# A change to a kernel

A Trainium2 kernel in raw Bass. Each change is traced through the code before it is run; then its result is given, and at the end why.

## The inputs

From the reference program:

~~~python
D_MODEL = 1024
BATCH = 1
SEQ = 512
DEPTH = 4
CHUNK = 64
N_META = 16
N_MIXERS = 4
EPS = 1e-6
NEG_INF = -1e30
ROPE_BASE = 10000.0
Q_BLOCK = 128
MLA_HEADS = 8
MLA_NOPE = 128
MLA_ROPE = 64
MLA_V = 128
MLA_QK = MLA_NOPE + MLA_ROPE
MLA_Q_LORA = 384
MLA_KV_LORA = 256
HGRN_EXPAND = 128
HGRN_HEADS = D_MODEL // HGRN_EXPAND
HGRN_DK = HGRN_EXPAND
HGRN_DV = D_MODEL // HGRN_HEADS
HGRN_CHUNK = 16
S5_GROUP = 16
S5_GROUPS = D_MODEL // S5_GROUP
S5_STATE = 64
S5_DT_MIN = 1e-3
S5_DT_MAX = 1e-1
RET_HEADS = 4
RET_DK = D_MODEL // RET_HEADS
RET_DV = 2 * RET_DK
FFN_HIDDEN = 2816
CONV_WIDTH = 3
N_MLA_L = (DEPTH + 3) // 4
N_HGRN_L = (DEPTH + 2) // 4
N_S5_L = (DEPTH + 1) // 4
N_RET_L = DEPTH // 4
kernel_name = "chunk_causal_hybrid_trunk"
F32 = jnp.float32
~~~

The reference program's inputs, by name, type and shape:

~~~text
x: float32 [1, 512, 1024]
meta_tokens: float32 [16, 1024]
norm_mix_g: float32 [4, 1024]
norm_ffn_g: float32 [4, 1024]
mla_w_down: float32 [1, 1024, 704]
mla_cq_norm_g: float32 [1, 384]
mla_ckv_norm_g: float32 [1, 256]
mla_w_uq: float32 [1, 384, 1536]
mla_w_ukv: float32 [1, 256, 2048]
mla_q_head_g: float32 [1, 192]
mla_k_head_g: float32 [1, 192]
mla_w_o: float32 [1, 1024, 1024]
hgrn_w_in: float32 [1, 1024, 4096]
hgrn_lb_logits: float32 [4, 1024]
hgrn_o_norm_g: float32 [1, 128]
hgrn_w_o: float32 [1, 1024, 1024]
s5_lam_re: float32 [1, 64, 64]
s5_lam_im: float32 [1, 64, 64]
s5_log_dt: float32 [1, 64]
s5_b_re: float32 [1, 64, 64, 16]
s5_b_im: float32 [1, 64, 64, 16]
s5_c_re: float32 [1, 64, 16, 64]
s5_c_im: float32 [1, 64, 16, 64]
s5_d: float32 [1, 1024]
s5_w_glu: float32 [1, 1024, 2048]
ret_w_in: float32 [1, 1024, 6144]
ret_gn_g: float32 [1, 2048]
ret_w_o: float32 [1, 2048, 1024]
ffn_w_up: float32 [4, 1024, 5632]
ffn_conv_w: float32 [4, 3, 5632]
ffn_conv_b: float32 [4, 5632]
ffn_w_down: float32 [4, 2816, 1024]
~~~

## The kernel

This version passes the check below. Parts that the changes do not touch are left out, as marked.

~~~python
from contextlib import ExitStack
import concourse.bass as bass
from concourse import mybir
F32 = mybir.dt.float32
F32R = mybir.dt.float32r
ALU = mybir.AluOpType
ACT = mybir.ActivationFunctionType
AX = mybir.AxisListType
P = 128
D = 1024
DT = D // P
SEQ, META = 512, 16
T = SEQ + META
HALF = T // 2
# ... lines 15 to 18 left out
RING = 4
AHEAD = 3
QB = SEQ // P
QUARTER = T // 4
SUMS = 848
NEWTON = ["bits", "y0", "a0", "b0", "y1", "a1", "b1", "y2", "a2", "b2"]
RSQRT = ["mean"] + NEWTON + ["root"]
LAST = "root"
HEADS = 8
NOPE, ROPE, VDIM = 128, 64, 128
# ... lines 29 to 31 left out
KT = FFN // P
# ... lines 33 to 42 left out
class Order:
    def __init__(self, sem, names, start=0):
        self.sem, self.names, self.start = sem, list(names), start
        self.index = {n: k for k, n in enumerate(self.names)}
        assert len(self.index) == len(self.names)
        self.at = 0
    def one(self, name):
        assert self.names[self.at] == name, (self.names[self.at], name)
        self.at = (self.at + 1) % len(self.names)
        return 1
    def step(self, name):
        self.one(name)
        return self.sem
    def done(self, name, round_=0):
        return round_ * len(self.names) + (self.start + self.index[name] + 1)
def plan(stages):
    units = {"mla": 30, "hgrn": 40, "s5": 2 * DT, "ret": 16 * RH, "ffn": 2 * KT + 3 * DT}
    tiles = {"mla": MLA_TILES, "hgrn": HGRN_TILES, "s5": S5_TILES, "ret": RET_TILES, "ffn": 2 * KT + DT}
    at, u, g = [], 0, 4
# ... lines 62 to 67 left out
def trunk(nc, a, stages):
    at, n_units = plan(stages)
# ... lines 70 to 73 left out
    with ctx:
        def sem(name):
            return ctx.enter_context(nc.semaphore(name))
        place = [nc.sbuf_base + (-nc.sbuf_base) % 32]
        def sb(name, shape, dt=F32, at=None):
# ... lines 79 to 82 left out
            if at is None:
                at = place[0]
# ... lines 85 to 96 left out
        ub = sb("ub", [P, 2, T + 2])
# ... lines 98 to 112 left out
        unit_done = sem("unit_done")
        tile_free = sem("tile_free")
# ... lines 115 to 130 left out
        def tile(g):
            return ps[:, g % 4, :, 0:HALF]
# ... lines 133 to 136 left out
        def load_unit(sp, u0, i=0, per=0):
# ... lines 138 to 141 left out
        def round_unit(act, u0, i=0, per=0):
# ... lines 143 to 149 left out
        def split_unit(pool, u0, i=0, per=0):
# ... lines 151 to 156 left out
        def project(pe, out, slot, b0, x, start, stop, inc=None, before={}):
            n = len(x)
            for k in range(n):
                if k in before:
                    pe.wait_ge(*before[k])
                for p, (w, v) in enumerate(((0, 0), (0, 1), (1, 0))):
                    for q in range(2):
                        mm = pe.matmul(out[:, q], wr[:, slot, w, b0 + k], x[k][v][:, q * HALF:(q + 1) * HALF],
                                       start=start and k == 0 and p == 0, stop=stop and k == n - 1 and p == 2)
            if inc is not None:
                mm.then_inc(inc, 1)
        def split_tiles(t, ks):
            return [(t[:, k, 0], t[:, k, 1]) for k in ks]
        def sums_pe(pe, g, col, srcs):
            for j, (src, rows) in enumerate(srcs):
                for q in range(4):
                    mm = pe.matmul(flat(g)[32 * q:32 * q + 32, col:col + QUARTER], ones[0:rows, 0:32],
                                   src[0:rows, q * QUARTER:(q + 1) * QUARTER],
                                   start=j == 0, stop=j == len(srcs) - 1, tile_position=(0, 32 * q))
            return mm
        def spread_pe(pe, g, root):
            for q in range(4):
                c = (q % 2) * QUARTER
                mm = pe.matmul(tile(g)[:, q // 2, c:c + QUARTER], pick[:, q:q + 1].broadcast_to([P, P]), root,
# ... lines 181 to 185 left out
            def one(name, ins, wait=True):
                ins.then_inc(o.sem, o.one((pre, name)))
                if wait:
                    dve.wait_ge(o.sem, o.done((pre, name), r))
# ... lines 190 to 405 left out
        def mla(n, u0, g0):
# ... lines 407 to 412 left out
            krot, sqkr, tab, misc = (work[:, k] for k in (6, 7, 8, 9))
# ... lines 414 to 427 left out
            P_SEQ = ["qn", "qr", "kn", "vv", "sum", "spreadq", "spreadk"]
            A_SEQ = [("S", 0), ("S", 1), ("T", 0), ("S", 2), ("O", 0), ("T", 1), ("S", 3), ("T", 2), ("S", 4),
                     ("O", 1), ("T", 3), ("O", 2), ("T", 4), ("O", 3), ("O", 4)]
            X_SEQ = [("S", 0), ("S", 1), "qn", ("T", 0), ("S", 2), "qr", ("O", 0), "kn", ("T", 1), ("S", 3),
# ... lines 432 to 440 left out
            l_dve = Order(sem("mla_l_dve"), [(k, s) for k in range(2) for s in RSQRT] +
# ... lines 442 to 445 left out
            p_dve = Order(sem("mla_p_dve"), ["up", "down", "turned", "vt", "vtm"] +
                          [("f", s) for s in ["mean0"] + NEWTON + ["root"]] +
                          ["qr", "kn", "kr"])
            p_act = Order(sem("mla_p_act"), ["sqqn", "sqqr", "sqkn"])
            p_pe = Order(sem("mla_p_pe"), ["qn", "kn", "sum", "spreadq", "spreadk"])
            a_dve = Order(sem("mla_a_dve"), [x for k, b in A_SEQ for x in
                                             {"S": ([("mask", b)] if b < QB else []) + [("max", b), ("bias", b)],
                                              "T": [], "O": []}[k] + ([("prob", b)] if k == "S" else [])])
            a_act = Order(sem("mla_a_act"), [({"S": "exp", "T": "copy", "O": "hi"}[k], b) for k, b in A_SEQ
                                             if (k, b) != ("T", QB)])
            a_pe = Order(sem("mla_a_pe"), A_SEQ)
# ... lines 457 to 480 left out
            def pe_(pe):
# ... lines 482 to 486 left out
                for k, (a0, a1, _) in enumerate(groups):
# ... lines 488 to 490 left out
                    sums_pe(pe, g, SUMS, [(lsq[t], P) for t in range(a0, a1)]).then_inc(l_pe.sem, l_pe.one(f"sum{k}"))
# ... lines 492 to 496 left out
                def proj(s, j, h0, i, g):
# ... lines 498 to 509 left out
                    elif s == "sum":
# ... lines 511 to 514 left out
                        pe.wait_ge(p_act.sem, p_act.done("sqkn", h0) + i * 2 * len(p_act.names))
                        sums_pe(pe, g, SUM_Q, [(sqn, P), (sqr, ROPE)])
                        sums_pe(pe, g, SUM_K, [(sqk, P), (sqkr, ROPE)]).then_inc(p_pe.sem, p_pe.one("sum"))
                    else:
                        k = int(s == "spreadk")
                        pe.wait_ge(p_dve.sem, p_dve.done(("f", LAST), h0) + i * 2 * len(p_dve.names))
                        spread_pe(pe, g, roots[:, k * QUARTER:(k + 1) * QUARTER]).then_inc(p_pe.sem, p_pe.one(s))
                def attend(s, j, h0, i, g):
                    k, b = s
                    pe.wait_ge(tile_free, g - 3 + i * W2)
                    R, K = rows(b), keys(b)
                    q0 = META + b * P if b < QB else 0
                    if k == "S":
                        pe.wait_ge(p_dve.sem, p_dve.done("kr", h0) + i * 2 * len(p_dve.names))
                        for c0, c1 in ((0, min(K, 512)), (512, K)):
                            if c0 < c1:
                                pe.matmul(flat(g)[0:R, c0:c1], qn[j][:, q0:q0 + R], kn[j][:, c0:c1], start=True, stop=False)
                                mm = pe.matmul(flat(g)[0:R, c0:c1], qr[j][0:ROPE, q0:q0 + R], kr[j][0:ROPE, c0:c1],
                                               start=False, stop=True)
                    elif k == "T":
# ... lines 535 to 538 left out
                        if b < QB:
                            mm = pe.transpose(flat(g)[0:META, 512:512 + R], prob[b % 2][0:R, 0:META], ident[0:R, 0:R])
                        else:
                            mm = pe.matmul(flat(g)[:, 512:512 + R], prob[b % 2][0:R, 0:P], ident[0:R, 0:R],
                                           start=True, stop=True)
                    else:
                        pe.wait_ge(p_dve.sem, p_dve.done("vtm", h0) + i * 2 * len(p_dve.names))
# ... lines 546 to 549 left out
                        mm = pe.matmul(flat(g)[:, 0:R], vt[j][0:META, 512:512 + P], pt[b % 2][0:META, 512:512 + R],
                                       start=b == QB, stop=True)
                    mm.then_inc(a_pe.sem, a_pe.one(s))
# ... lines 553 to 562 left out
            def dve_(dve):
                norm_dve(dve, n, g0)
                for t in range(6):
                    g = g0 + 1 + t
                    dve.wait_ge(unit_done, u0 + t + 1)
                    dve.tensor_tensor(halves(lat[t]), tile(g), halves(rstd[:]), ALU.mult).then_inc(tile_free, 1)
                dve.wait_ge(consts_in, 32)
                for k, (a0, a1, width) in enumerate(groups):
                    dve.wait_ge(l_pe.sem, l_pe.done(f"sum{k}"))
                    mean_rsqrt(dve, g0 + 7 + k, [SUMS], width, lroots[k], scratch, l_dve, k)
# ... lines 573 to 586 left out
                def proj(s, j, h0, i, g):
                    D2 = len(p_dve.names) * 2
                    if s == "qn" or s == "kn":
# ... lines 590 to 592 left out
                        dve.wait_ge(p_act.sem, p_act.done(a_, h0) + i * 2 * len(p_act.names))
                        dve.tensor_scalar(halves(dst), tile(g), par[:, col:col + 1], None, ALU.mult).then_inc(tile_free, 1)
                    elif s == "qr":
                        dve.wait_ge(p_act.sem, p_act.done("sqqr", h0) + i * 2 * len(p_act.names))
# ... lines 597 to 599 left out
                    elif s == "vv":
                        dve.wait_ge(unit_done, uH + 2 * h0 + 2 + i * 4)
                        dve.tensor_copy(halves(vfm), tile(g)).then_inc(tile_free, 1)
                    elif s == "sum":
                        dve.wait_ge(p_pe.sem, p_pe.done("sum", h0) + i * 2 * len(p_pe.names))
                        dve.tensor_copy(vt[j][:, 0:512], flat(g)[:, 0:512]).then_inc(p_dve.sem, p_dve.one("vt"))
                        dve.tensor_copy(vt[j][0:META, 512:512 + P], flat(g)[0:META, 512:512 + P])\
                           .then_inc(p_dve.sem, p_dve.one("vtm"))
# ... lines 608 to 623 left out
                def attend(s, j, h0, i, g):
                    k, b = s
                    R, K = rows(b), keys(b)
                    A2 = 2 * len(a_dve.names)
                    if k == "S":
                        st = stat[0:R, 8 * b:8 * b + 4]
                        dve.wait_ge(a_pe.sem, a_pe.done(s, h0) + i * 2 * len(a_pe.names))
                        if b < QB:
                            dve.memset(flat(g)[0:64, K - 64:K], NEG).then_inc(a_dve.sem, a_dve.one(("mask", b)))
                            dve.wait_ge(a_dve.sem, a_dve.done(("mask", b), h0) + i * A2)
                        dve.reduce_max(st[:, 0:1], flat(g)[0:R, 0:K], AX.X).then_inc(a_dve.sem, a_dve.one(("max", b)))
                        dve.wait_ge(a_dve.sem, a_dve.done(("max", b), h0) + i * A2)
                        dve.tensor_scalar(st[:, 1:2], st[:, 0:1], -SCALE, None, ALU.mult)\
                           .then_inc(a_dve.sem, a_dve.one(("bias", b)))
                        dve.wait_ge(a_act.sem, a_act.done(("exp", b), h0) + i * 2 * len(a_act.names))
                        dve.reciprocal(st[:, 3:4], st[:, 2:3]).then_inc(tile_free, 1)
                        dve.wait_ge(tile_free, g + 1 + i * W2)
                        dve.tensor_scalar(prob[b % 2][0:R, 0:K], prob[b % 2][0:R, 0:K], st[:, 3:4], None, ALU.mult)\
                           .then_inc(a_dve.sem, a_dve.one(("prob", b)))
                    elif k == "T":
                        dve.wait_ge(a_pe.sem, a_pe.done(s, h0) + i * 2 * len(a_pe.names))
                        if b < QB:
                            dve.wait_ge(a_act.sem, a_act.done(("copy", b), h0) + i * 2 * len(a_act.names))
                        dve.tensor_copy(pt[b % 2][0:META, 512:512 + R], flat(g)[0:META, 512:512 + R]).then_inc(tile_free, 1)
                    else:
                        q0 = META + b * P if b < QB else 0
                        dve.wait_ge(a_act.sem, a_act.done(("hi", b), h0) + i * 2 * len(a_act.names))
# ... lines 651 to 661 left out
            def act_(act):
# ... lines 663 to 677 left out
                def proj(s, j, h0, i, g):
                    u = uH + 2 * h0
                    A2 = 2 * len(p_act.names)
                    if s == "qn":
                        round_unit(act, u + AHEAD, i, 4)
                        act.wait_ge(p_pe.sem, p_pe.done(s, h0) + i * 2 * len(p_pe.names))
                        act.activation(halves(sqn), tile(g), ACT.Square).then_inc(p_act.sem, p_act.one("sqqn"))
                    elif s == "qr":
                        act.wait_ge(unit_done, u + 1 + i * 4)
                        act.activation(sqr[0:ROPE].rearrange("p (a b) -> p a b", a=2), tile(g)[0:ROPE], ACT.Square)\
                            .then_inc(p_act.sem, p_act.one("sqqr"))
                    elif s == "kn":
                        round_unit(act, u + 1 + AHEAD, i, 4)
                        act.wait_ge(p_pe.sem, p_pe.done(s, h0) + i * 2 * len(p_pe.names))
                        act.activation(halves(sqk), tile(g), ACT.Square).then_inc(p_act.sem, p_act.one("sqkn"))
                def attend(s, j, h0, i, g):
                    k, b = s
                    R, K = rows(b), keys(b)
                    if k == "S":
                        st = stat[0:R, 8 * b:8 * b + 4]
                        act.wait_ge(a_dve.sem, a_dve.done(("bias", b), h0) + i * 2 * len(a_dve.names))
                        act.wait_ge(a_pe.sem, PROB_READ(b, h0) + i * 2 * len(a_pe.names))
                        act.activation(prob[b % 2][0:R, 0:K], flat(g)[0:R, 0:K], ACT.Exp, bias=st[:, 1:2], scale=SCALE,
                                       accum_out=st[:, 2:3]).then_inc(a_act.sem, a_act.one(("exp", b)))
                    elif k == "T" and b < QB:
                        act.wait_ge(a_pe.sem, a_pe.done(s, h0) + i * 2 * len(a_pe.names))
                        act.activation(pt[b % 2][:, 0:P * (b + 1)], flat(g)[:, 0:P * (b + 1)], ACT.Copy)\
                            .then_inc(a_act.sem, a_act.one(("copy", b)))
                    elif k == "O":
                        q0 = META + b * P if b < QB else 0
                        act.wait_ge(a_pe.sem, a_pe.done(s, h0) + i * 2 * len(a_pe.names))
                        hi = hid[:, bass.ds(h0 + 2 * i, 1), 0, q0:q0 + R].rearrange("p a b -> p (a b)")
                        act.activation(hi, flat(g)[:, 0:R], ACT.Copy).then_inc(a_act.sem, a_act.one(("hi", b)))
                walk(None, proj, attend, act)
                out_act(act, n + 1, uO)
            def PROB_READ(b, h0):
                if b < 2:
                    v = a_pe.done(("T", b + 2 if b else 4), h0 - 1)
                    return max(v, 1)
                return a_pe.done(("T", b - 2), h0)
# ... lines 718 to 728 left out
        def hgrn(n, u0, g0):
            C, NC = 16, T // 16
            names = ("q16", "kinv", "kt16", "q32", "k32", "q64", "k64", "q128", "k128", "vfm", "gate", "qraw", "sigq",
                     "fg", "kk", "G", "E", "Ei", "Et", "graw", "sigg", "o", "sqo", "ms", "fac", "masks")
            b_ = {x: work[:, k] for k, x in enumerate(names)}
            vt = work[:, 26:28].rearrange("p a b -> p (a b)")
            kt = scr[:, 0:2].rearrange("p a b -> p (a b)")
# ... lines 736 to 754 stand in the diff
                    head = s.rstrip("'") if isinstance(s, str) else s
                    out.append((head, isinstance(s, str) and s.endswith("'"), g))
                    g += head not in NO_TILE
                return out, g
            prologue, gX = numbered(P_SEQ, g0 + 1)
            body, gX1 = numbered(X_SEQ, gX)
            PER = gX1 - gX
            assert PER % 4 == 0
            epilogue, gO = numbered(A_SEQ, gX + PER * (HEADS - 1))
# ... lines 764 to 769 stand in the diff
                with eng.Fori(0, HEADS - 1) as i:
                    for s, next_, g in body:
                        if next_:
                            project_(s, 1, i, g)
                        else:
                            attend(s, 0, i, g)
                for s, _, g in epilogue:
                    attend(s, HEADS - 1, 0, g)
            consts_in = sem("hgrn_consts")
# ... lines 779 to 792 stand in the diff
                first_tiles_pe(pe, n, u0, g0)
                x = split_tiles(xs, range(DT))
                def proj(s, r, i, g):
                    if s in NO_TILE or s in ("f", "q") and r == 0:
# ... lines 797 to 809 stand in the diff
                    if s == "VK":
                        pe.wait_ge(p_dve.sem, p_dve.done("k128", r + i))
                        pe.wait_ge(p_act.sem, p_act.done("k128m", r + i))
                        for b in range(QB):
                            c = slice(META + b * P, META + (b + 1) * P)
                            pe.transpose(f[:, b * P:(b + 1) * P], b_["vfm"][:, c], ident[:])
                        for b in range(QB):
                            c = slice(META + b * P, META + (b + 1) * P)
                            mm = pe.transpose(f[:, 512 + b * P:512 + (b + 1) * P], b_["k128"][:, c], ident[:])
                    elif s == "M":
                        pe.transpose(f[0:META, 0:P], b_["vfm"][:, 0:META], ident[:])
                        pe.transpose(f[0:META, P:2 * P], b_["k128"][:, 0:META], ident[:])
                        mm = pe.matmul(f[0:META, 256:256 + META], b_["kinv"][:, 0:META], b_["q16"][:, 0:META],
                                       start=True, stop=True)
                    elif s == "OM":
                        pe.wait_ge(tile_free, g_of("M", g) + 1 + i * PER)
                        pe.matmul(f[:, 0:META], vt[0:META, 512:640], at_[1][0:META, 0:META], start=True, stop=True)
                        mm = pe.matmul(f[:, 512:640], kt[0:META, 512:640], vt[0:META, 512:640], start=True, stop=True)
                    elif s == "N":
                        pe.wait_ge(a_dve.sem, a_dve.done(("f", LAST), r + i))
                        mm = spread_pe(pe, g, root)
                    elif s[0] == "S":
                        b = s[1]
                        c = slice(META + b * P, META + (b + 1) * P)
                        for lv, (k_, q_) in enumerate((("kinv", "q16"), ("kt16", "q16"), ("k32", "q32"), ("k64", "q64"))):
                            mm = pe.matmul(f[:, lv * P:(lv + 1) * P], b_[k_][:, c], b_[q_][:, c], start=True, stop=True)
                        if b < QB - 1:
                            pe.wait_ge(tile_free, g_of("VK", g) + 1 + i * PER)
                            mm = pe.matmul(f[:, 512:640], kt[:, b * P:(b + 1) * P], vt[:, b * P:(b + 1) * P],
                                           start=True, stop=True)
                    else:
# ... lines 841 to 852 stand in the diff
                out_pe(pe, uO, gO, split_tiles(hid, range(HEADS)))
            def g_of(s, g):
                seq = epilogue if g >= gX + PER * (HEADS - 1) else body
                return [x for t, next_, x in seq if t == s and not next_][0]
            def dve_(dve):
                dve.wait_ge(consts_in, 48)
# ... lines 859 to 884 left out
                def proj(s, r, i, g):
                    R = r + i
                    if s in UNIT_OF:
                        dst = {"f": "fg", "q": "qraw", "i": "vfm", "g": "graw"}[s]
                        dve.wait_ge(unit_done, u0 + 4 * r + UNIT_OF[s] + 1 + i * 4)
                        dve.tensor_tensor(halves(b_[dst]), tile(g), halves(rstd[:]), ALU.mult).then_inc(tile_free, 1)
                    elif s == "e1":
                        dve.wait_ge(p_act.sem, p_act.done("sigf", R))
# ... lines 893 to 897 left out
                    elif s == "e2":
                        dve.wait_ge(p_act.sem, p_act.done("ln", R))
                        dve.tensor_tensor_scan(b_["G"], scan_mask, b_["fg"], 0.0, ALU.mult, ALU.add)\
                           .then_inc(p_dve.sem, p_dve.one("G"))
                        dve.wait_ge(p_dve.sem, p_dve.done("G", R))
                        Gv = b_["G"].rearrange("p (a b) -> p a b", b=C)
# ... lines 904 to 910 stand in the diff
                        tt(b_["kinv"], b_["kk"], b_["Ei"], ALU.mult, "kinv")
                        tt(b_["kt16"], b_["kk"], b_["Et"], ALU.mult, "kt16")
                    elif s == "e5":
                        dve.wait_ge(p_act.sem, p_act.done("sigg", R))
                        tt(b_["gate"], b_["graw"], b_["sigg"], ALU.mult, "gate")
                        dve.wait_ge(p_dve.sem, p_dve.done("gate", R))
                    elif s == "e4":
                        dve.tensor_copy(d16, b_["E"].rearrange("p (a b) -> p a b", b=C)[:, :, C - 1])\
# ... lines 919 to 922 left out
                        for name, src, dst in (("d32", dd[0], d32), ("d64", dd[1], d64), ("d128", dd[2], d128)):
                            tt(dst, src[:, :, 0], src[:, :, 1], ALU.mult, name)
                            dve.wait_ge(p_dve.sem, p_dve.done(name, R))
                        for lv, (w, src, dst) in enumerate(((16, ("q16", "kt16"), ("q32", "k32")),
                                                            (32, ("q32", "k32"), ("q64", "k64")),
                                                            (64, ("q64", "k64"), ("q128", "k128")))):
                            nb = SEQ // (2 * w)
                            if lv:
                                dve.wait_ge(p_act.sem, p_act.done(src[1], R))
# ... lines 932 to 936 left out
                def attend(s, r, i, g):
                    R = r + i
                    f = flat(g)
                    if s == "VK":
                        dve.wait_ge(a_act.sem, a_act.done("vt", R))
                        dve.tensor_copy(kt[:, 0:512], f[:, 512:1024]).then_inc(tile_free, 1)
                    elif s == "M":
                        dve.wait_ge(a_pe.sem, a_pe.done(s, R))
                        dve.tensor_copy(vt[0:META, 512:640], f[0:META, 0:P]).then_inc(a_dve.sem, a_dve.one("vtm"))
                        dve.tensor_copy(kt[0:META, 512:640], f[0:META, P:2 * P]).then_inc(a_dve.sem, a_dve.one("ktm"))
                        dve.tensor_tensor(at_[1][0:META, 0:META], f[0:META, 256:256 + META], b_["masks"][0:META, 0:META],
                                          ALU.mult).then_inc(tile_free, 1)
# ... lines 949 to 955 stand in the diff
                        mean_rsqrt(dve, gq, [SUMS], P, root, b_["sqo"], a_dve, "f", R, free=gq + 1 + i * PER)
                    elif s == "N":
                        dve.wait_ge(a_pe.sem, a_pe.done(s, R))
                        dve.scalar_tensor_tensor(halves(b_["o"]), halves(b_["o"]), g_o, tile(g), ALU.mult, ALU.mult)\
                           .then_inc(tile_free, 1)
                        dve.wait_ge(tile_free, g + 1 + i * PER)
                    elif s == "F":
                        dve.wait_ge(a_pool.sem, a_pool.done("lo", R) - 1)
                        tt(b_["fac"], b_["o"], b_["gate"], ALU.mult, "gated", a_dve)
                        dve.wait_ge(a_dve.sem, a_dve.done("gated", R))
                    elif s[0] == "S":
                        b = s[1]
                        dve.wait_ge(a_pe.sem, a_pe.done(s, R))
                        if b:
                            dve.wait_ge(a_dve.sem, a_dve.done(("at", b - 1), R))
# ... lines 971 to 978 stand in the diff
                        dve.tensor_reduce(at_[b % 2], mk.rearrange("p (l t) -> p t l", t=P), AX.X, ALU.add)\
                           .then_inc(a_dve.sem, a_dve.one(("at", b)))
                    else:
# ... lines 982 to 990 stand in the diff
                        else:
                            out.then_inc(a_dve.sem, a_dve.one("o3"))
                walk(dve, proj, attend)
                out_dve(dve, n + 1, uO, gO)
            def act_(act):
# ... lines 996 to 998 left out
                act.dma_start(misc[:, 336:372], a["hgrn_par"]).then_inc(consts_in, 16)
                act.wait_ge(c_dve.sem, c_dve.done("sub3"))
                act.activation(le, lg, ACT.Exp).then_inc(c_act.sem, c_act.one("exp"))
                def f(out, x, func, name, o=p_act, **kw):
# ... lines 1003 to 1005 left out
                def proj(s, r, i, g):
                    R = r + i
                    if s in UNIT_OF:
                        round_unit(act, u0 + 4 * r + UNIT_OF[s] + AHEAD, i, 4)
                    if s in ("f", "q", "g"):
                        act.wait_ge(tile_free, g + 1 + i * PER)
                        src = {"f": "fg", "q": "qraw", "g": "graw"}[s]
                        dst = {"f": "fg", "q": "sigq", "g": "sigg"}[s]
                        f(b_[dst], b_[src], ACT.Sigmoid, "sig" + s)
                    elif s == "e1":
                        act.wait_ge(p_dve.sem, p_dve.done("k", R))
                        f(b_["fg"], b_["fg"], ACT.Ln, "ln")
                    elif s == "e2":
                        act.wait_ge(p_dve.sem, p_dve.done("tail", R))
                        f(b_["E"], b_["G"], ACT.Exp, "E")
                        f(b_["Ei"], b_["G"], ACT.Exp, "Ei", scale=-1.0)
                        f(b_["Et"], b_["Et"], ACT.Exp, "Et")
                    elif s == "e4":
                        act.wait_ge(p_dve.sem, p_dve.done("kt16", R))
                        for w, src, dst in ((16, ("q16", "kt16"), ("q32", "k32")), (32, ("q32", "k32"), ("q64", "k64")),
                                            (64, ("q64", "k64"), ("q128", "k128"))):
                            if w > 16:
                                act.wait_ge(p_dve.sem, p_dve.done(src[1], R))
                                act.wait_ge(p_act.sem, p_act.done(src[1], R))
                            f(v(dst[0], w)[:, :, 0], v(src[0], w)[:, :, 0], ACT.Copy, dst[0])
                            f(v(dst[1], w)[:, :, 1], v(src[1], w)[:, :, 1], ACT.Copy, dst[1])
                        f(b_["k128"][:, 0:META], b_["kt16"][:, 0:META], ACT.Copy, "k128m")
                def attend(s, r, i, g):
                    R = r + i
# ... lines 1035 to 1041 stand in the diff
                        act.wait_ge(a_dve.sem, a_dve.done("gated", R))
                        hi = hid[:, bass.ds(R, 1), 0].rearrange("p a b -> p (a b)")
                        f(hi, b_["fac"], ACT.Copy, "hi", a_act)
                walk(act, proj, attend)
                out_act(act, n + 1, uO)
            def pool_(pool):
                pool.sem_inc(a_pool.sem, 1)
                def proj(s, r, i, g):
                    if s in UNIT_OF:
                        split_unit(pool, u0 + 4 * r + UNIT_OF[s] + AHEAD, i, 4)
                def attend(s, r, i, g):
                    if s == "F":
                        pool.wait_ge(a_act.sem, a_act.done("hi", r + i))
# ... lines 1055 to 1061 left out
        def s5(n, u0, g0):
# ... lines 1063 to 1065 left out
            NC = T // C
            Q = 4
# ... lines 1068 to 1073 left out
            U = [take(T) for _ in range(2)]
            R = [take(T).rearrange("p (q n) -> p q n", q=Q) for _ in range(2)]
            b_in, c_in = (take(2 * NPAIR * 16).rearrange("p (c a s) -> p c a s", c=2, s=16) for _ in range(2))
            FT = take(2 * Q * P).rearrange("p (c q s) -> p c q s", c=2, q=Q)
            Fp = take(2 * Q * C * 32).rearrange("p (c q m s) -> p c q m s", c=2, q=Q, m=C)
            EP = [take(2 * Q * (C + 1) * 32).rearrange("p (c q m s) -> p c q m s", c=2, q=Q, m=C + 1) for _ in range(2)]
            KT = [take(Q * P).rearrange("p (q s) -> p q s", q=Q) for _ in range(2)]
            gel = take(T)
            half_a, half_b = (take(2 * Q * (C + 1) * 16) for _ in range(2))
            own_a, own_b = (take(2 * Q * C * 16) for _ in range(2))
# ... lines 1084 to 1086 left out
            S = [spare[:, (12 + 2 * k) * T:(14 + 2 * k) * T] for k in range(2)]
# ... lines 1088 to 1091 left out
            V = ps[:, pair_v:pair_v + 2].rearrange("p a b c -> p (a b) c")
            ft_bank, k_bank = ps[:, pair_f, 0], ps[:, pair_f, 1]
            Y = ps[:, g0 % 4]
            lre, lim, ldt, mag, zre, zim, sn, cs, ang, sh, dt, are, kk, rr, pp, t0 = (
                ub[:, 0, 2 + NPAIR * k:2 + NPAIR * (k + 1)] for k in range(16))
            mag4 = sn
            def table(row, k, count):
                return ub[:, row, 2 + NPAIR * k:2 + NPAIR * (k + count)].rearrange("p (m a) -> p m a", a=NPAIR)
            t1 = ub[:, 1, 2:2 + NPAIR]
# ... lines 1101 to 1111 left out
            SETUP = [("dt", x) for x in EXP] + ["x"] + [("mag", x) for x in EXP] + \
# ... lines 1113 to 1115 left out
                [(f"sq{k}", x) for k in range(2) for x in ("a", "b", "s", "c")] + \
# ... lines 1117 to 1123 left out
            prep = Order(sem("s5_prep"), ["ea0", "ea1", "eb0", "eb1", "e0", "e1"])
# ... lines 1125 to 1133 left out
            def pe_(pe):
# ... lines 1135 to 1138 left out
                def transposes(t, c):
# ... lines 1140 to 1143 left out
                    for q in range(Q):
                        mm = pe.transpose(ft_bank[:, q * P:(q + 1) * P], Fp[:, c, q].rearrange("p m s -> p (m s)"), ident[:])
                    mm.then_inc(ft_pe, 1)
                def lags(t):
                    pe.wait_ge(prep.sem, prep.done("e1", t))
# ... lines 1149 to 1152 left out
                    for q in range(Q):
# ... lines 1154 to 1157 left out
                        mm = pe.matmul(k_bank[0:32, q * P:q * P + 32], ident[:, 0:32], skip[:, Q * t + q],
                                       start=False, stop=True, tile_position=(0, 0))
                    mm.then_inc(k_pe, 1)
                def inputs(t):
# ... lines 1162 to 1164 left out
                    for q in range(Q):
                        pe.wait_ge(u_copied, 16 * t + 4 * (q + 1))
                        for c in range(2):
                            mm = pe.matmul(V[:, q, c * NC:(c + 1) * NC], FT[:, c, q], U[t % 2][:, q * NC:(q + 1) * NC],
                                           start=True, stop=True)
                    mm.then_inc(v_pe, 1)
                def outputs(t):
# ... lines 1172 to 1175 left out
                    for i in range(C):
                        col = (i % 2) * NC
                        for x in range(3):
                            for q in range(Q):
                                rows = slice(32 * q, 32 * q + 32)
                                if x == 0:
                                    mm = pe.matmul(Y[rows, i // 2, col:col + NC], KT[t % 2][:, q, 32 * i:32 * i + 32],
                                                   U[t % 2][:, q * NC:(q + 1) * NC], start=True, stop=False,
                                                   tile_position=(0, 32 * q))
                                else:
                                    at_ = (x - 1) * T + q * NC
                                    mm = pe.matmul(Y[rows, i // 2, col + 1:col + NC], EP[t % 2][:, x - 1, q, i + 1],
                                                   S[t % 2][:, at_:at_ + NC - 1], start=False, stop=x == 2,
                                                   tile_position=(0, 32 * q))
                    mm.then_inc(y_pe, 1)
# ... lines 1191 to 1200 left out
                for m in range(2 * DT):
                    pe.wait_ge(lo_ready, u0 + m + 1)
                    pe.wait_ge(tile_free, gO + m - 3)
                    project(pe, tile(gO + m), (u0 + m) % RING, 0, split_tiles(hid, range(DT)), True, True, unit_done,
# ... lines 1205 to 1295 left out
            def setup_turns(dve, m):
                for lv, k in SHARE.get(m, ()):
                    N, at_ = (1 << lv, 1 << lv) if lv < 7 else (NC - P, P)
# ... lines 1299 to 1330 left out
            def dve_(dve):
                norm_dve(dve, n, g0, scr[:, 0, 32:])
                dve.wait_ge(consts_in, 48)
                def one(o, name, ins):
                    ins.then_inc(o.sem, o.one(name))
# ... lines 1336 to 1395 left out
                for m in range(DT):
                    val, gate = gO + 2 * m, gO + 2 * m + 1
                    gated = work[:, 10]
# ... lines 1399 to 1401 left out
                    dve.tensor_tensor(halves(gated), tile(val), halves(work[:, 8 + m % 2]), ALU.mult).then_inc(tile_free, 1)
# ... lines 1403 to 1494 left out
        def ret(n, u0, g0):
# ... lines 1496 to 1506 left out
            st = [st_[:, s:s + SEQ - b * P] for b, s in enumerate(starts)]
# ... lines 1508 to 1514 left out
            HEAD = ["VA", "VB", "VM", "SM", "S01", "S23", "q0'", "q1'", "O0", "O1", "O2", "O3", "k0'", "k1'", "MEAN",
                    "v0'", "v1'", "v2'", "VAR", "v3'", "g0'", "g1'", "g2'", "g3'"]
            ALONE = [s for s in HEAD if s[-1] != "'"]
            PER = len(HEAD) + DT
# ... lines 1519 to 1550 left out
            p_act = Order(sem("ret_p_act"), [f"silu{t}" for t in range(4)])
            a_pe = Order(sem("ret_a_pe"), ALONE + ["SPREAD"])
            a_act = Order(sem("ret_a_act"), ["VA", "VB"] + [f"sq{t}" for t in range(4)] +
# ... lines 1554 to 1559 left out
            def pe_(pe):
# ... lines 1561 to 1573 left out
                def attend(s, r, i, g, seq):
# ... lines 1575 to 1577 left out
                    if s in ("VA", "VB"):
                        for b in range(2):
                            blk = b + 2 * (s == "VB")
                            for t in range(4):
                                mm = pe.transpose(f[:, b * 512 + t * P:b * 512 + (t + 1) * P],
                                                  vfm[t][:, META + blk * P:META + (blk + 1) * P], ident[:])
                    elif s == "VM":
                        for t in range(4):
                            mm = pe.transpose(f[0:META, t * P:(t + 1) * P], vfm[t][:, 0:META], ident[:])
                    elif s == "SM":
                        pe.wait_ge(p_dve.sem, p_dve.done("k2", R))
                        for c, q0, q1 in ((0, META, T), (512, 0, META)):
                            for t in range(2):
                                mm = pe.matmul(f[0:META, c:c + q1 - q0], krot[t][:, 0:META], qrot[t][:, q0:q1],
                                               start=t == 0, stop=t == 1)
                    elif s[0] == "S":
                        for j in range(2):
                            b = int(s[1 + j])
                            k0 = META + b * P
                            for t in range(2):
                                mm = pe.matmul(f[:, j * 512:j * 512 + T - k0], krot[t][:, k0:k0 + P], qrot[t][:, k0:T],
                                               start=t == 0, stop=t == 1)
                    elif s[0] == "O":
# ... lines 1601 to 1606 left out
                        for b in range(QB):
                            mm = pe.matmul(f[:, b * P:SEQ], vtok[:, b, d], st[b], start=False, stop=b == QB - 1)
                    elif s == "MEAN":
                        pe.wait_ge(a_dve.sem, a_dve.done("s2", R))
                        for q in range(2):
                            mm = pe.matmul(tile(g)[:, q], ones[:], fac[:, q * HALF:(q + 1) * HALF], start=True, stop=True)
                    else:
                        pe.wait_ge(a_dve.sem, a_dve.done("v2", R))
                        mm = sums_pe(pe, g, SUMS, [(scr[:, 0], P)])
# ... lines 1616 to 1626 left out
            def g_of(s, g, seq):
                return g - (seq.index("O0") - seq.index(s))
            def dve_(dve):
                norm_dve(dve, n, g0)
                def one(order, name, ins):
                    ins.then_inc(order.sem, order.one(name))
# ... lines 1633 to 1695 left out
                def squares(R):
                    for k in range(3):
                        dve.wait_ge(a_act.sem, a_act.done(f"sq{k + 1}", R))
                        one(a_dve, f"v{k}", dve.tensor_tensor(scr[:, 0], scr[:, 0], scr[:, k + 1], ALU.add))
                        dve.wait_ge(a_dve.sem, a_dve.done(f"v{k}", R))
# ... lines 1701 to 1928 left out
def _s5_arrays(z):
    import numpy as np
    G, NPAIR, K = D // 16, D // 32, 16
# ... lines 1932 to 1971 left out
def _blocks(w):
    import numpy as np
    K, M = w.shape
# ... lines 1975 to 2033 left out
~~~

## The check

Each version is built for the chip and then run in the instruction-level simulator with its race detector on. The run must end, and the outputs must be finite and agree with the reference within bounds. A version can fail by a data race, a semaphore race, a deadlock, NaN or inf, wrong values, a read of memory that it has not written, or a refusal by the build. The simulator fills memory that was never written with NaN and refuses most reads of bytes that still belong to an earlier tile.

## Change 1, to the kernel above

~~~diff
--- before.py
+++ after.py
@@ -736,19 +736,18 @@
             mk = scr[:, 2, 0:512]
             misc = scr[:, 3]
             at_ = [misc[:, 0:128], ub[:, 1, 2:130]]
-            state = misc[:, 128:256]
-            us = [ub[:, 1, 130:258], ub[:, 1, 258:386]]
+            state = [misc[:, 128:256]] + [b_["ms"][:, QUARTER + k * P:QUARTER + (k + 1) * P] for k in range(QB - 1)]
             d16, d32, d64, d128 = misc[:, 256:289], misc[:, 290:306], misc[:, 306:314], misc[:, 314:318]
             lb, lb1, g_o = misc[:, 320:328], misc[:, 328:336], misc[:, 336:337]
             lg, le, lm, ls = misc[:, 340:372], misc[:, 372:404], misc[:, 404:412], misc[:, 412:420]
             scan_mask = ub[:, 0, 2:]
             root = b_["ms"][:, 0:QUARTER]
-            P_SEQ = ["f", "q", "e1", "e2", "i", "e3", "e4", "g", "e5"]
-            A_SEQ = ["VK", "M", ("S", 0), "OM", ("S", 1), ("O", 0), ("S", 2), ("O", 1), ("S", 3), ("O", 2), ("O", 3),
-                     "Q", "N", "F"]
-            X_SEQ = ["VK", "M", "f'", ("S", 0), "q'", "OM", "e1'", ("S", 1), ("O", 0), ("S", 2), "e2'",
-                     ("O", 1), ("S", 3), "i'", ("O", 2), "e3'", ("O", 3), "Q", "e4'", "g'", "N", "F", "e5'"]
-            NO_TILE = ("e1", "e2", "e3", "e4", "e5", "Q", "F")
+            P_SEQ = ["f", "e1", "e2", "q", "e3", "i", "e4", "g", "e5"]
+            A_SEQ = ["VK", "M", "OM", ("S", 0), ("S", 1), ("O", 0), ("S", 2), ("O", 1), ("S", 3), ("O", 2), ("O", 3),
+                     "sq", "Q", "N", "F"]
+            X_SEQ = ["VK", "M", "f'", "OM", ("S", 0), "e1'", "e2'", "q'", ("S", 1), ("O", 0), ("S", 2), ("O", 1), ("S", 3),
+                     "e3'", "i'", ("O", 2), ("O", 3), "sq", "e4'", "Q", "g'", "N", "F", "e5'"]
+            NO_TILE = ("e1", "e2", "e3", "e4", "e5", "sq", "Q", "F")
             def numbered(seq, g):
                 out = []
                 for s in seq:
@@ -764,6 +763,7 @@
             assert gO + DT == g0 + 1 + HGRN_TILES, (gO + DT - g0 - 1)
             uO = u0 + 4 * HEADS
             UNIT_OF = {"f": 0, "q": 1, "i": 2, "g": 3}
+            SPLIT = 3
             def walk(eng, project_, attend):
                 for s, _, g in prologue:
                     project_(s, 0, 0, g)
@@ -779,14 +779,14 @@
             c_dve = Order(sem("hgrn_c_dve"), ["m1", "m2", "max", "sub0", "sub1", "sub2", "sub3", "s1", "s2", "sum", "rec",
                                               "lb", "lb1"])
             c_act = Order(sem("hgrn_c_act"), ["exp"])
-            p_act = Order(sem("hgrn_p_act"), ["sigf", "sigq", "ln", "E", "Ei", "Et", "q32", "k32", "q64", "k64",
+            p_act = Order(sem("hgrn_p_act"), ["sigf", "ln", "E", "Ei", "Et", "sigq", "q32", "k32", "q64", "k64",
                                               "q128", "k128", "k128m", "sigg"])
             p_dve = Order(sem("hgrn_p_dve"), ["forget", "k", "G", "tail", "q", "q16", "kinv", "kt16",
                                               "d16", "d32", "d64", "d128", "q32", "k32", "q64", "k64", "q128", "k128", "gate"])
-            a_pe = Order(sem("hgrn_a_pe"), A_SEQ[:-1])
+            a_pe = Order(sem("hgrn_a_pe"), [s for s in A_SEQ if s not in ("sq", "F")])
             a_dve = Order(sem("hgrn_a_dve"),
-                          ["vtm", "ktm", ("mk", 0), ("at", 0), "om", ("mk", 1), ("at", 1), ("st", 0), ("mk", 2), ("at", 2),
-                           ("st", 1), ("at", 3), ("st", 2), "o3"] + [("f", s) for s in RSQRT[1:]] + ["gated"])
+                          ["vtm", "ktm", "om", ("mk", 0), ("at", 0), ("mk", 1), ("at", 1), ("mk", 2), ("at", 2),
+                           ("at", 3), "o3"] + [("f", s) for s in RSQRT[1:]] + ["gated"])
             a_act = Order(sem("hgrn_a_act"), ["vt", "sqo", "hi"])
             a_pool = Order(sem("hgrn_a_pool"), ["lo"], start=1)
             def pe_(pe):
@@ -797,13 +797,22 @@
                         return
                     pe.wait_ge(lo_ready, u0 + 4 * r + UNIT_OF[s] + 1 + i * 4)
                     pe.wait_ge(tile_free, g - 3 + i * PER)
-                    project(pe, tile(g), (u0 + UNIT_OF[s]) % RING, 0, x, True, True, unit_done)
+                    slot = (u0 + UNIT_OF[s]) % RING
+                    if r and s == "g":
+                        project(pe, tile(g), slot, 0, x[:SPLIT], True, False)
+                        squares(i, g)
+                        project(pe, tile(g), slot, SPLIT, x[SPLIT:], False, True, unit_done)
+                    else:
+                        project(pe, tile(g), slot, 0, x, True, True, unit_done)
+                def squares(R, g):
+                    pe.wait_ge(a_act.sem, a_act.done("sqo", R))
+                    sums_pe(pe, g_of(("O", QB - 1), g), SUMS, [(b_["sqo"], P)]).then_inc(a_pe.sem, a_pe.one("Q"))
                 def attend(s, r, i, g):
-                    if s == "F":
+                    if s in ("sq", "F"):
                         return
                     if s == "Q":
-                        pe.wait_ge(a_act.sem, a_act.done("sqo", r + i))
-                        sums_pe(pe, g_of(("O", QB - 1), g), SUMS, [(b_["sqo"], P)]).then_inc(a_pe.sem, a_pe.one(s))
+                        if r:
+                            squares(r, g)
                         return
                     pe.wait_ge(tile_free, g - 3 + i * PER)
                     f = flat(g)
@@ -841,12 +850,9 @@
                         b = s[1]
                         c = slice(META + b * P, META + (b + 1) * P)
                         pe.wait_ge(a_dve.sem, a_dve.done(("at", b), r + i))
-                        if b:
-                            pe.wait_ge(a_dve.sem, a_dve.done(("st", b - 1), r + i))
-                        else:
-                            pe.wait_ge(tile_free, g_of("OM", g) + 1 + i * PER)
+                        pe.wait_ge(tile_free, g_of(("S", b - 1) if b else "OM", g) + 1 + i * PER)
                         pe.matmul(f[:, 0:P], vt[:, b * P:(b + 1) * P], at_[b % 2], start=True, stop=False)
-                        mm = pe.matmul(f[:, 0:P], state, b_["q128"][:, c], start=False, stop=True)
+                        mm = pe.matmul(f[:, 0:P], state[b], b_["q128"][:, c], start=False, stop=True)
                     mm.then_inc(a_pe.sem, a_pe.one(s))
                 walk(pe, proj, attend)
                 pe.wait_ge(a_pool.sem, a_pool.done("lo", HEADS - 1))
@@ -904,7 +910,7 @@
                         tt(b_["Et"].rearrange("p (a b) -> p a b", b=C), Gv[:, :, C - 1:C].broadcast_to([P, NC, C]), Gv,
                            ALU.subtract, "tail")
                     elif s == "e3":
-                        dve.wait_ge(p_act.sem, p_act.done("Et", R))
+                        dve.wait_ge(p_act.sem, p_act.done("sigq", R))
                         tt(b_["qraw"], b_["qraw"], b_["sigq"], ALU.mult, "q")
                         dve.wait_ge(p_dve.sem, p_dve.done("q", R))
                         tt(b_["q16"], b_["qraw"], b_["E"], ALU.mult, "q16")
@@ -949,7 +955,9 @@
                     elif s == "OM":
                         dve.wait_ge(a_pe.sem, a_pe.done(s, R))
                         dve.tensor_copy(b_["o"][:, 0:META], f[:, 0:META]).then_inc(a_dve.sem, a_dve.one("om"))
-                        dve.tensor_copy(state, f[:, 512:640]).then_inc(tile_free, 1)
+                        dve.tensor_copy(state[0], f[:, 512:640]).then_inc(tile_free, 1)
+                    elif s == "sq":
+                        return
                     elif s == "Q":
                         dve.wait_ge(a_pe.sem, a_pe.done(s, R))
                         gq = g_of(("O", QB - 1), g)
@@ -971,8 +979,10 @@
                         masked = dve.tensor_tensor(mk, f[:, 0:512], b_["masks"][:, 0:512], ALU.mult)
                         if b < QB - 1:
                             masked.then_inc(a_dve.sem, a_dve.one(("mk", b)))
+                            dve.wait_ge(tile_free, g_of(("S", b - 1) if b else "OM", g) + 1 + i * PER)
+                            dve.scalar_tensor_tensor(state[b + 1], state[b], d128[:, b:b + 1], f[:, 512:640], ALU.mult, ALU.add)\
+                               .then_inc(tile_free, 1)
                             dve.wait_ge(a_dve.sem, a_dve.done(("mk", b), R))
-                            dve.tensor_copy(us[b % 2], f[:, 512:640]).then_inc(tile_free, 1)
                         else:
                             masked.then_inc(tile_free, 1)
                             dve.wait_ge(tile_free, g + 1 + i * PER)
@@ -982,9 +992,6 @@
                         b = s[1]
                         c = slice(META + b * P, META + (b + 1) * P)
                         dve.wait_ge(a_pe.sem, a_pe.done(s, R))
-                        if b < QB - 1:
-                            dve.scalar_tensor_tensor(state, state, d128[:, b:b + 1], us[b % 2], ALU.mult, ALU.add)\
-                               .then_inc(a_dve.sem, a_dve.one(("st", b)))
                         out = dve.tensor_copy(b_["o"][:, c], f[:, 0:P])
                         if b < QB - 1:
                             out.then_inc(tile_free, 1)
@@ -1035,7 +1042,7 @@
                     if s == "VK":
                         act.wait_ge(a_pe.sem, a_pe.done(s, R))
                         f(vt[:, 0:512], flat(g)[:, 0:512], ACT.Copy, "vt", a_act)
-                    elif s == "Q":
+                    elif s == "sq":
                         act.wait_ge(a_dve.sem, a_dve.done("o3", R))
                         f(b_["sqo"], b_["o"], ACT.Square, "sqo", a_act)
                     elif s == "F":
~~~

### Trace

1. The diff in order.
- Buffers: `state` becomes four [P,128] views, slot 0 in `misc[:, 128:256]` and slots 1 to 3 in `b_["ms"]` from column 132; `us` is dropped.
- `P_SEQ`, `A_SEQ`, `X_SEQ`: OM moves before S0, e1'/e2' before q', e3' after S3, e4' before Q; a new tile-less step `sq` appears.
- `SPLIT = 3`.
- Semaphore lists: `p_act` moves `sigq` after `Et`; `a_pe` is filtered; `a_dve` loses the `st` entries and moves `om`.
- PE proj: "g" is split at k=3 with `squares` between the parts. PE "Q" acts only when `r` is nonzero.
- PE "O": waits on tile_free and reads `state[b]`.
- DVE e3 waits on `sigq`. DVE OM fills `state[0]`. DVE S makes the state update; DVE O loses it.
- ACT squares under `sq`.

2. Space in `ms`. QUARTER = 528/4 = 132; the slots are 132:260, 260:388 and 388:516, and a row holds T = 528. `root` is `ms[:, 0:132]`, so nothing overlaps it. Lines that are left out could use `ms` in other ways; the printed ones use only `root`. The first writer of slot b+1 is the DVE `scalar_tensor_tensor` in S b, and slot 0 is written in OM, each before any O read of that slot.

3. Tile numbering. Body tiles: VK, M, f, OM, S0, q, S1, O0, S2, O1, S3, i, O2, O3, g, N = 16. PER is 16, so `PER % 4 == 0` holds. The epilogue has VK, M, OM, four S, four O and N = 12. The prologue still numbers f, q, i, g in that order, so `first_tiles_pe` and the unit slots agree. Tiles VK=0, M=1, f=2, OM=3, S0=4, q=5, S1=6, O0=7, S2=8, O1=9, S3=10, i=11, O2=12, O3=13, g=14, N=15, relative to the trip.

4. Do the counted names match the issue order? On DVE: M gives vtm, ktm; OM gives om; S0 mk0, at0; S1 mk1, at1; S2 mk2, at2; S3 at3; O3 o3; Q the `f` names; F gated. That is the new `a_dve` list. PE gives VK, M, OM, S0, S1, O0, S2, O1, S3, O2, O3, then Q inside g', then N, which matches `a_pe`. ACT gives sigf, ln, E, Ei, Et, sigq, the e4 copies, sigg, matching `p_act`. The `one` assertion holds in prologue, body and epilogue.

5. Is tile_free raised in tile order? All raises are DVE's, in walk order; O3 is freed in Q through `free=gq + 1`, before g' frees tile 14 and N frees 15. Threshold `g + 1` therefore means tile g freed.

6. The state chain. S0 waits `g_of("OM")+1`, so `state[0]` has landed; it writes `state[1]` and frees tile 4. S1 waits tile 4 +1, then reads `state[1]`; S2 likewise writes `state[3]`. The Trainium skill, on VectorE, warns that its drain does not make a same-engine read after write safe; these tile_free waits are the needed semaphores. PE O0 waits OM freed, O1 S0 freed, O3 S2 freed: every slot read is complete. With `i * PER` added, the middle trips give the same relations, and the epilogue's `g_of` picks its own numbers.

7. Could the next head overwrite a slot still being read? `state[3]` is last read by PE O3; DVE waits `a_pe` O3 before its copy, long before the next S2. `state[0]` is rewritten by OM after the same wait. Closed for each slot, the others being read earlier.

8. In S the update's increment frees the tile, while `masked` also reads it. The old code waited on mk before its freeing copy; now the wait comes after. Can PE reuse the bank while `masked` reads? The Trainium skill gives VectorE a strict FIFO and says a later instruction starts only as the pipe empties, so the later instruction's completion follows the PSUM reads of the earlier one. The wait on mk still stands before `tensor_reduce` reads `mk`. The update takes one PSUM tensor, `f[:, 512:640]`, one SBUF tensor and a [P,1] scalar: legal on VectorE.

9. `d128` moves from a read in O to a read in S. It is rewritten in e4', after S2 on DVE, and e4 waits each product. `mk`'s reuse still has the wait on ("at", b-1).

10. `at_` reuse with OM earlier. `at_[1][0:16]` is written in M and read by PE OM, which waits M freed. S1 rewrites `at_[1]` after DVE's OM step waited `a_pe` OM. S2 rewrites `at_[0]` after O0, S3 `at_[1]` after O1. Ordered.

11. Projection moved earlier. e1'/e2' write fg, kk, G, Et and, on ACT, E, Ei, Et. PE's S steps read kinv, q16, kt16, k32, q32, k64, q64 and, in S0 to S2, `kt` and `vt`, none of those. The previous readers of E, Ei, Et and kk are DVE e3 and e4, earlier on DVE, and ACT waits `tail`. G's previous ACT readers ended before e3's old-round wait: `sigq` comes after Et in ACT's count, so it covers E, Ei, Et as well. e3' overwrites kinv, q16, kt16 after DVE waited `a_pe` S3, and O reads only q128.

12. Does ACT e4' overwrite q128 under PE O2 or O3? ACT waits kt16, which now comes before O2. However `sq` stands before e4' on ACT and waits `o3`, raised after O3 completed. DVE's own part comes after its O3 wait. This question closes on that `sq` wait.

13. The split g. The first part uses `stop` False with k 0 to 2, `start` only at k=0, p=0; the second uses b0 = 3 and x[3:], five tiles, start False, and raises unit_done. Between, `sums_pe` writes tile 13, columns 848 to 980, its second bank; tile 14 occupies other banks, so its written-bits stand. O3's copy is done, since sqo waits o3. In the body r=1 and `squares(i, g)` serves head i; the epilogue's `if r` with r=7 serves head 7; the prologue's r=0 takes the whole projection.

14. Is there a cycle? PE g' waits S3 freed and its lo_ready, whose rounding and splitting came at f'. Then it waits sqo: ACT waits only o3. DVE e4' waits ACT's copies, issued after sq, with no PE need; then DVE Q waits PE's squares. ACT q' now follows e1'/e2', which need DVE S0 and f'; PE gives both before q'. PE O1 waits S0 freed, earlier on DVE. Nothing returns to itself.

15. No fault follows from the printed lines. The riskiest access is ACT's e4' write of q128, ordered by `act.wait_ge(a_dve.sem, a_dve.done("o3", R))`; next is the freeing by the state update in S. What remains is the left-out code around `ms`. The forecast is a pass.

Verdict before the run: it passes the check (chance of passing: 87 in 100).

### Result

The version passed the check. It also gave the right result on a Trainium2 chip.

## Why change 1 passed

A near version read memory that it had not written, or went out of bounds:

~~~text
RuntimeError: Attempt to read data for sbuf tensor work_63 (id: 20) accessed memory that's potentially conflicting with
  - hid_51 (line 86, 
~~~

From that version to this one:

~~~diff
--- before.py
+++ after.py
@@ -911,5 +911,5 @@
                            ALU.subtract, "tail")
                     elif s == "e3":
-                        dve.wait_ge(p_act.sem, p_act.done("Et", R))
+                        dve.wait_ge(p_act.sem, p_act.done("sigq", R))
                         tt(b_["qraw"], b_["qraw"], b_["sigq"], ALU.mult, "q")
                         dve.wait_ge(p_dve.sem, p_dve.done("q", R))
~~~

The easiest break is the reordering around `sigq`. Before the change ACT ran `sigf`, `sigq`, `ln`, `E`, `Ei`, `Et`, so a wait on `Et` also covered `sigq`. Now `"e1", "e2", "q"` in `P_SEQ`, and the matching `p_act` list, put `sigq` after `Et`. DVE's e3 reads it in `tt(b_["qraw"], b_["qraw"], b_["sigq"], ALU.mult, "q")`. That is ordered by `dve.wait_ge(p_act.sem, p_act.done("sigq", R))`, the last count in that ACT run, so it covers `E`, `Ei` and `Et` too.

The near version differs only in that wait, on `Et`. ACT's Sigmoid waits for DVE's q step to free the tile, while DVE, with `Et` already counted, can go straight to e3 and read `b_["sigq"]`, a column of `work`, before its write. The message reports a read of `work_63` that conflicts with `hid_51`: bytes not yet written under the new name. The part shown names no instruction, so e3's `sigq` operand is the likely reader. The same early multiply could also overwrite `qraw` under ACT's read (not run).

The rule comes from the code: of its own list, a counted wait covers the entries up to its own and none after it.

The trace in hindsight. The forecast was right. Step 4 confirmed the new ACT order and step 11 used the `sigq` wait, but only as cover for `E`, `Ei`, `Et`; e3's own read of `sigq` was never tested.

Step 8 is false in "a later instruction starts only as the pipe empties": the VectorE page adds that a next op that is not held starts earlier. Bank reuse has a firmer order: PE's O of block b waits on ("at", b), which follows the `mk` wait, before that PSUM slot is rewritten.

Step 11 is false in "O reads only q128": O also reads `vt`, `at_[b % 2]` and `state[b]`; e3' writes none of them.

Step 15 left unseen uses of `ms` open; the pass found no fault there.

To carry over. When steps are reordered under counted semaphores, check for each consumer that the entry it waits on still comes at or after every producer it reads, above all where one wait covered an earlier entry implicitly.
